# A change to a kernel

A Trainium2 kernel in raw Bass. Each change is traced through the code before it is run; then its result is given, and at the end why.

## The inputs

From the reference program:

~~~python
D_MODEL = 1024
BATCH = 1
SEQ = 256
DEPTH = 1
LRU_WIDTH = 512
LRU_BLOCKS = 8
LRU_BD = LRU_WIDTH // LRU_BLOCKS
LRU_C = 8.0
CONV_W = 4
DIFF_HEADS = 4
DIFF_HD = 64
DIFF_QBLK = 128
SWA_HEADS = 8
SWA_KV_HEADS = 2
SWA_GROUP = SWA_HEADS // SWA_KV_HEADS
SWA_HD = 64
WINDOW = 128
SWA_BLK = WINDOW
N_BRANCHES = 3
BRANCH_WIDTH = 512
REL_BUCKETS = 32
REL_MAX_DIST = 128
N_ATTN_HEADS = DIFF_HEADS + SWA_HEADS
N_EXPERTS = 32
TOP_K = 4
D_FF = 1024
SWIGLU_LIMIT = 7.0
SWIGLU_ALPHA = 1.702
MOE_BLK = 128
NORM_EPS = 1e-6
NEG_INF = -1e30
IN_SPLITS = (LRU_WIDTH, LRU_WIDTH,
             DIFF_HEADS * 2 * DIFF_HD, DIFF_HEADS * 2 * DIFF_HD, DIFF_HEADS * 2 * DIFF_HD,
             SWA_HEADS * SWA_HD, SWA_KV_HEADS * SWA_HD, SWA_KV_HEADS * SWA_HD,
             N_BRANCHES * D_MODEL)
IN_WIDTH = sum(IN_SPLITS)
MEM_LEN = 256
SSM_WIDTH = 512
SSM_GROUP = 16
SSM_GROUPS = SSM_WIDTH // SSM_GROUP
SSM_STATE = 64
DSA_HEADS = 8
DSA_HEAD_DIM = 64
IDX_HEADS = 4
IDX_DIM = 64
def setup_inputs(seed=0):
    out = dict(first_inputs(seed))
    for name, value in second_inputs(seed + 1).items():
        if name != "x":
            out[name + "_2"] = value
    return out
def setup_inputs(seed=0):
    import zlib
    import numpy as np
    out = dict(_drawn_inputs(seed))
    spreads = {}
    factors = {'norm_mix': 3.009,
     'lru_ba': 8.0,
     'lru_bx': 8.0,
     'diff_qnorm': 3.5,
     'diff_knorm': 8.0,
     'diff_subln': 3.221,
     'swa_qnorm': 6.079,
     'swa_knorm': 4.982,
     'swa_sinks': 5.72,
     'b1': 4.225,
     'b2': 5.015,
     'g_mem_2': 8.0,
     'lam_re_2': 200.0,
     'c_re_2': 175.616,
     'g_q_2': 30.292,
     'g_k_2': 28.281,
     'g_qm_2': 8.0,
     'g_km_2': 8.0,
     'b_expert_2': 34.092,
     'lam_im_2': 64.0,
     'log_dt_2': 64.0,
     'b_re_2': 64.0,
     'b_im_2': 64.0,
     'c_im_2': 64.0,
     'w_glu_2': 4.536,
     'g_ffn_2': 6.79,
     'b_group_2': 8.0}
    for name, (base, spread) in spreads.items():
        noise = np.random.default_rng([zlib.crc32(name.encode()), seed]).standard_normal(out[name].shape)
        drawn = base * np.exp(spread * noise) if base else spread * noise
        out[name] = jnp.asarray(drawn.astype(out[name].dtype))
    for name, factor in factors.items():
        out[name] = (out[name] * factor).astype(out[name].dtype)
    return out
~~~

## The kernel

This version passes the check below. Parts that the changes do not touch are left out, as marked.

~~~python
import math
from contextlib import ExitStack
import numpy as np
import concourse.bass as bass
from concourse import mybir
ALU = mybir.AluOpType
ACT = mybir.ActivationFunctionType
F32 = mybir.dt.float32
I32 = mybir.dt.int32
AX = mybir.AxisListType.X
NSLOT = 7
SLOT = 4096
NEG = -1.0e30
LOW = -3.0e38
NE = 32
# ... lines 16 to 21 left out
ALL = (0, 1, 2, 3, 4, 5, 6, 7)
# ... lines 23 to 44 left out
        self.e, self.sem, self.n, self.met = e, sem, 0, {}
    def wait_ge(self, sem, value):
        if self.met.get(id(sem), 0) < value:
            self.e.wait_ge(sem, value)
            self.met[id(sem)] = value
# ... lines 50 to 57 left out
    def mark(self):
        return (self.sem, self.n)
def bc(ap, axis, shape):
    return ap.unsqueeze(axis).to_broadcast(shape)
def kpn(w):
    return w.rearrange("(k p) n -> p k n", p=128)
# ... lines 64 to 72 left out
def build(nc, a, out, ctx):
    sem = lambda name: ctx.enter_context(nc.semaphore(name))
    s_pe, s_act, s_dve, s_pool = (sem(n) for n in ("s_pe", "s_act", "s_dve", "s_pool"))
# ... lines 76 to 78 left out
        sem(n) for n in ("s_rt", "s_b1", "s_b2", "s_pos", "s_ssm", "s_bc", "s_r2", "s_out"))
# ... lines 80 to 85 left out
    psum = ctx.enter_context(nc.psum_tensor("ps", [128, 4096], F32))
    banks = [psum[:, 512 * i:512 * i + 512] for i in range(8)]
    gd = nc.dram_tensor("bias_rows", (12, 384), F32).ap()
    pe, act, dve, pool, got, wts, slot, bank = (Marks(0) for _ in range(8))
    read = Marks((s_pe, 0))
    tables = (pe, act, dve, pool, got, wts, slot, bank, read)
    def A(off, *shape, part=None):
        n = int(np.prod(shape))
        return cut(ar[:, off:off + n] if part is None else ar[part[0]:part[1], off:off + n], shape)
    def RG_(i, off, *shape):
        n = int(np.prod(shape))
        return cut(ring[:, i * SLOT + off:i * SLOT + off + n], shape)
    def ps(*name):
        return banks[bank[name if len(name) > 1 else name[0]]]
# ... lines 100 to 104 left out
    XV, XNV, YV = A(X, 2, 1024), A(XN, 2, 1024), A(Y, 2, 1024)
    HV = A(HT, 8, 256)
    GM, GF = A(GMo, 1024), A(GFo, 1024)
    KMT, VM = A(KMTo, 4, 256), A(VMo, 2, 512)
    ident, j8, ones, iota, upper = (A(CST + 128 * i, 128) for i in range(5))
    VC = A(VCo, 128)
    CMB, RK, CO_, CNI = A(COL, 2, 32), A(COL + 64, 2, 32), A(COL + 128, 2, 32), A(COL + 192, 32)
# ... lines 112 to 120 left out
    A1, A2, cc, sp, spt, halfb = cols(8), cols(8), cols(8), cols(4), cols(4), cols(8)
# ... lines 122 to 126 left out
    FLG = [small[:, 100 + 2 * i:102 + 2 * i] for i in range(2)]
    rows, row_at = {}, [0]
# ... lines 129 to 141 left out
        rows[name] = row_at[0]
# ... lines 143 to 165 left out
    MEMT = A(Y, 8, 256)
# ... lines 167 to 177 stand in the diff
    CT, SEL = A(10256, 256, part=(0, 32)), A(10512, 2, 32)
    AT = [A(2048 * i, 8, 256) for i in range(2)]
    TMP = [[A(4096 + 768 * i + 256 * j, 256) for j in range(3)] for i in range(2)]
    B1P = A(6144, 2048, part=(0, 32))
    OD2, OM, OSS, QMT = A(6144, 4, 256), A(7168, 4, 256), A(8192, 4, 256), A(9216, 4, 256)
    PT_TMP = 6144
# ... lines 184 to 188 left out
    TAB = ring[:, 4 * SLOT:6 * SLOT].rearrange("p (j f n) -> p j f n", j=16, f=2)
# ... lines 190 to 202 left out
    MSK, RL, VAL, SCO = A(GMo + 960, 2, 256), A(8192, 4, 256), A(GMo + 1472, 256), A(GMo + 1728, 256)
    KD, KID = A(GMo + 1472, 2, 128), A(GMo + 1728, 2, 128)
    NJ = A(7168, 2048)
    W36, B36 = A(9216, 8, 36), A(9504, 36)
# ... lines 207 to 212 left out
    HALF = lambda h: slice(512 * h, 512 * h + 512)
    TB = lambda tb: slice(128 * tb, 128 * tb + 128)
    def fetcher(q, sems, done, tag=()):
        held, turn, count = [None] * NSLOT, {}, [0] * NSLOT
        def fetch(name, src, *shape, lane):
            k = turn.get(lane, 0)
            turn[lane] = k + 1
            i = lane[k % len(lane)]
            if held[i] is not None:
                q.wait_ge(done, pe[("free",) + held[i]])
            q.e.dma_start(RG_(i, 0, *shape), src).then_inc(sems[i], 16)
            count[i] += 16
            held[i] = tag + name
            slot[tag + name], wts[tag + name] = i, count[i]
        return fetch
    def sync(q):
        fetch = fetcher(q, s_w, s_pe)
# ... lines 230 to 237 left out
        for name, c0, n in (("xr", 0, 512), ("gr", 512, 512), ("dq", 1024, 512), ("dk", 1536, 512),
                            ("dv", 2048, 512), ("sq", 2560, 512), ("skv", 3072, 256)):
# ... lines 240 to 245 left out
        for h in range(2):
            fetch(("wo", 1, h), kpn(a["w_out"][0])[:, :, HALF(h)], 8, 512, lane=d1)
# ... lines 248 to 259 stand in the diff
            fetch((name,), w_in2[:, :, c0:c0 + n], 8, n, lane=d2)
# ... lines 261 to 263 left out
        for n in (2, 1, 0):
            for h in range(2):
                fetch(("up", n, h), kpn((a["w_up_ssm_2"], a["w_up_dsa_2"], a["w_up_mem_2"])[n][0])[:, :, HALF(h)],
                      4, 512, lane=d2)
# ... lines 268 to 279 stand in the diff
            q.e.dma_start(out[0, 128 * tb:128 * tb + 128, :], XV[:, tb, :]).then_inc(s_out, 16)
        q.wait_ge(s_out, 32)
    class Tensor:
        def __init__(self, t, sems, tag=()):
            self.t, self.sems, self.tag, self.held, self.turn = t, sems, tag, {}, {}
        def claim(self, *name, lane=ALL):
            name = name if len(name) > 1 else name[0]
            k = self.turn.get(lane, 0)
            self.turn[lane] = k + 1
            i = lane[k % len(lane)]
            if i in self.held:
                self.t.wait_ge(*read[self.held[i]])
            self.held[i] = name
            bank[name] = i
            return banks[i]
        def weights(self, *name):
            name = self.tag + name
            self.t.wait_ge(self.sems[slot[name]], wts[name])
            return slot[name]
        def free(self, *name):
            pe[("free",) + self.tag + name] = self.t.n
        def sums(self, o, pairs):
# ... lines 302 to 312 stand in the diff
        tensor_start(t, w)
# ... lines 314 to 319 left out
    def tensor_start(t, w):
# ... lines 321 to 328 left out
        def ada(p, h):
            i = w.weights("ada", p, h)
            W = RG_(i, 0, 8, 512)
# ... lines 332 to 384 left out
    def tensor_features(t, w, name, src=None):
        for k in range(8):
            b = w.claim(name, k)
            for tb in range(2):
                ins = t.e.transpose(b[:, TB(tb)], (XNV if src is None else src)[:, tb, TB(k)], ident)
            pe[name, k] = t(ins)
    def proj_f(t, w, name):
        W = RG_(w.weights(name), 0, 8, 512)
# ... lines 393 to 397 left out
        W = RG_(w.weights(name), 0, 8, n)
        for tb in range(2):
# ... lines 400 to 403 left out
        c, tb, half = i // 4, i // 2 % 2, i % 2
        if half == 0:
            w.claim("gate", blk, c, tb, lane=FILL)
        W = RG_(w.weights("gate", blk, c), 0, 8, 512)
# ... lines 408 to 495 left out
    def tensor_merge(t, w, blk, name, srcs, order):
        for n in order:
            t.wait_ge(s_dve, dve["branch", blk, n])
            for h in range(2):
                W = RG_(w.weights(name, n, h), 0, 4, 512)
# ... lines 501 to 507 left out
    def tensor_out(t, w, blk):
# ... lines 509 to 511 left out
        W = [RG_(w.weights("wo", blk, h), 0, 8, 512) for h in range(2)]
        for tb in range(2):
            for h in range(2):
                b = w.claim("wo", blk, tb, h)
                pe["wo", blk, tb, h] = w.sums(b[:, :], [(MT[:, k, TB(tb)], W[h][:, k, :]) for k in range(8)])
# ... lines 517 to 522 stand in the diff
        for tb in range(2):
            pe["rt", m, tb] = w.sums(b[:, 64 * tb:64 * tb + n], [(HV[:, k, TB(tb)], W[:, k, :]) for k in range(8)])
        for k in range(0, 8, 2):
# ... lines 526 to 532 stand in the diff
        w.sums(b[:, 0:32], [(upper, SEL[:, 0, :])])
        w.sums(b[:, 32:64], [(upper, SEL[:, 1, :]), (ones, SEL[:, 0, :])])
        pe["rk", m] = w.sums(b[:, 64:96], [(ones, SEL[:, 0, :]), (ones, SEL[:, 1, :])])
# ... lines 536 to 543 stand in the diff
            b = w.claim("hg", m, u, h, lane=lane)
            for k in range(4):
                pe["hg", m, u, h, k] = w.sums(b[:, TB(k)], [(XNV[:, tb, TB(4 * h + k)], SB[u % 2][:, tb, :])
# ... lines 547 to 556 stand in the diff
        tensor_features(t, w, "h2")
# ... lines 558 to 561 left out
        for tb in range(2):
# ... lines 563 to 566 left out
        for tb in range(2):
# ... lines 568 to 571 left out
        t.wait_ge(s_dve, dve["flag", 1])
# ... lines 573 to 629 stand in the diff
        tensor_features(t, w, "h3")
# ... lines 631 to 639 left out
        for i in range(2):
# ... lines 641 to 646 left out
            t.wait_ge(s_bc, got["bc"])
# ... lines 648 to 729 left out
        t.wait_ge(s_act, act["yg"])
        W = RG_(w.weights("glu"), 0, 4, 512)
# ... lines 732 to 737 left out
    def tensor_moe2(t, w):
        e = t.e
# ... lines 740 to 778 stand in the diff
    class Region:
        def __init__(self, q, m, sem_):
# ... lines 781 to 783 left out
            flag = FLG[m - 1][0:1, 0:1].bitcast(I32)
            q.wait_ge(s_dve, dve["flag", m])
# ... lines 786 to 790 left out
        def __exit__(self, *exc):
            if exc[0] is None:
                p_pe, p_act, p_dve, _ = past_sems[self.m - 1]
# ... lines 794 to 796 left out
    def sync_past1(q):
        p_pe, p_act, p_dve, p_w = past_sems[0]
# ... lines 799 to 806 left out
    def sync_past2(q):
        p_pe, p_act, p_dve, p_w = past_sems[1]
        with Region(q, 2, None) as r:
            fetch = fetcher(r, p_w, p_pe, ("past2",))
# ... lines 811 to 815 left out
    def down(t, w, m, x, nk, name):
        for h in range(2):
            W = RG_(w.weights(name, x, h), 0, nk, 512)
# ... lines 819 to 822 left out
    def tensor_past1(t):
        pe["end", 1] = t.n
        p_pe, p_act, p_dve, p_w = past_sems[0]
        with Region(t, 1, p_pe) as r:
            w = Tensor(r, p_w, ("past1",))
            tensor_features(r, w, "ph")
            r.wait_ge(p_dve, dve["ph"])
            r.wait_ge(s_pb, 16)
            for x in range(NE):
                for s in range(4):
                    W = RG_(w.weights("w1", x, s), 0, 8, 512)
                    for f in range(2):
                        b = w.claim("p1", x, 2 * s + f)
                        for par in range(2):
                            c0 = 256 * f + par
# ... lines 838 to 843 left out
                r.wait_ge(p_dve, dve["pa", 1, x])
                down(r, w, 1, x, 8, "w2")
            pe["past", 1] = r.n
    def tensor_past2(t):
        pe["end", 2] = t.n
        p_pe, p_act, p_dve, p_w = past_sems[1]
        with Region(t, 2, p_pe) as r:
            w = Tensor(r, p_w, ("past2",))
            for x in range(NE):
                for f in range(4):
                    W = [RG_(w.weights(nm, x), 0, 8, 512) for nm in ("w_gate_2", "w_up_2")]
# ... lines 855 to 860 left out
                r.wait_ge(p_dve, dve["pa", 2, x])
# ... lines 862 to 872 left out
    def vector_past1(q):
        dve["end", 1] = q.n
        p_pe, p_act, p_dve, p_w = past_sems[0]
        with Region(q, 1, p_dve) as v:
            for k in range(8):
                v.wait_ge(p_pe, pe["ph", k])
                n = v(v.own.tensor_copy(HV[:, k, :], ps("ph", k)[:, 0:256]))
                read["ph", k] = v.mark()
            dve["ph"] = n
            for x in range(NE):
                for f in range(8):
                    glu, lin, sg = TMP[f % 2]
# ... lines 885 to 897 left out
    def vector_past2(q):
        dve["end", 2] = q.n
        p_pe, p_act, p_dve, p_w = past_sems[1]
# ... lines 901 to 915 left out
    def scalar_past1(q):
        act["end", 1] = q.n
        p_pe, p_act, p_dve, p_w = past_sems[0]
        with Region(q, 1, p_act) as s:
            for x in range(NE):
                for f in range(8):
                    s.wait_ge(p_dve, dve["pglu", x, f])
# ... lines 923 to 926 left out
        p_pe, p_act, p_dve, p_w = past_sems[1]
# ... lines 928 to 944 left out
        for tb in range(2):
# ... lines 946 to 950 left out
        for tb in range(2):
# ... lines 952 to 963 left out
    def turned_v(v, name, dst, n, gain, after=None):
# ... lines 965 to 981 left out
        v(v.own.scalar_tensor_tensor(out=cc, in0=cc, scalar=1.0, in1=vcol("c", 0, 8), op0=ALU.add, op1=ALU.mult))
# ... lines 983 to 1033 left out
        for A_, nm, p in ((A1, "norm_mix", 0), (A2, "norm_ffn", 1)):
# ... lines 1035 to 1077 left out
        v(v.own.scalar_tensor_tensor(out=XR, in0=XR, scalar=1.0, in1=bc(sp, 2, [128, 4, 256]),
                                     op0=ALU.add, op1=ALU.mult))
        dve["rg"] = v.n
        v(v.own.scalar_tensor_tensor(out=XC, in0=IG, scalar=1.0, in1=XC, op0=ALU.add, op1=ALU.mult))
        v.wait_ge(s_act, act["aa"])
        v(v.own.tensor_tensor(IG, AA, AA, ALU.mult))
        dve["mult"] = v(v.own.scalar_tensor_tensor(out=XR, in0=IG, scalar=1.0, in1=XR, op0=ALU.add, op1=ALU.mult))
# ... lines 1085 to 1155 left out
        for tb in range(2):
# ... lines 1157 to 1179 left out
    def vector_ranks(v, m, cap):
        v(v.own.tensor_scalar(SEL, CMB, 0.0, None, ALU.not_equal))
        dve["sel", m] = v.n
        v.wait_ge(s_pe, pe["rk", m])
        b = ps("rk", m)
        rk = b[:, 0:64].rearrange("p (b n) -> p b n", b=2)
        v(v.own.tensor_scalar(CO_, rk, float(cap), None, ALU.is_ge))
        v(v.own.tensor_tensor(CO_, CO_, CMB, ALU.mult))
        v(v.own.scalar_tensor_tensor(out=RK, in0=rk, scalar=1.0, in1=SEL, op0=ALU.add, op1=ALU.mult))
        v(v.own.tensor_scalar(RK, RK, -1.0, None, ALU.add))
        if m == 1:
            v(v.own.tensor_copy(CNI.bitcast(I32), b[:, 64:96]))
        F = FLG[m - 1]
        v(v.own.tensor_reduce(F[:, 0:1], b[:, 64:96], AX, ALU.max))
# ... lines 1194 to 1218 stand in the diff
        v(v.own.reciprocal(rx, ssx))
        dve["xn2"] = scaled_rows(v, XNV, XV, rx)
# ... lines 1221 to 1227 left out
        for tb in range(2):
            v(v.own.max(TOP[:, tb, :], E[:, tb, :]))
        dve["nm", 1] = v(v.own.tensor_scalar(NM, TOP[:, :, 0], -1.0, None, ALU.mult))
        v(v.own.memset(TOP[:, :, 4:8], LOW))
        for tb in range(2):
# ... lines 1233 to 1235 left out
        v(v.own.tensor_tensor(CMB, CMB, E2[:, :, 0:32], ALU.mult))
        v(v.own.tensor_reduce(SM, CMB, AX, ALU.add))
# ... lines 1238 to 1244 stand in the diff
        for tb in range(2):
            for h in range(2):
                v.wait_ge(s_pe, pe["y0", tb, h])
# ... lines 1248 to 1275 stand in the diff
        v(v.own.tensor_scalar(k, k, MAGIC, None, ALU.add))
# ... lines 1277 to 1280 left out
    def vector_dense2(v):
        for tb in range(2):
# ... lines 1283 to 1305 left out
        own = KD
        v(v.own.tensor_tensor(own, PR.rearrange("p (b q) -> p b q", b=2), bc(ident, 1, [128, 2, 128]), ALU.mult))
        v(v.own.tensor_reduce(POS, own, AX, ALU.add))
        for tb in range(2):
# ... lines 1310 to 1360 left out
        w1, w2 = (NJ[:, 896 * i:896 * i + 896].rearrange("p (b h w) -> p b h w", b=2, w=32) for i in range(2))
# ... lines 1362 to 1430 left out
        for c in range(4):
# ... lines 1432 to 1447 left out
            C, S = TAB[:, js, 0, :], TAB[:, js, 1, :]
# ... lines 1449 to 1460 left out
        for tb in range(2):
# ... lines 1462 to 1466 left out
    def vector_moe2(v):
# ... lines 1468 to 1480 left out
        for tb in range(2):
            v(v.own.max(T8[:, tb, :], E16[:, tb, :]))
        dve["nm", 2] = v(v.own.tensor_scalar(NM, T8[:, :, 0], -1.0, None, ALU.mult))
        v(v.own.memset(T8[:, :, 1:8], LOW))
        for tb in range(2):
# ... lines 1486 to 1492 left out
        for tb in range(2):
            v(v.own.max(T8[:, tb, :], E40[:, tb, :]))
        v.wait_ge(s_act, act["gg"])
        dve["nm", 3] = v(v.own.tensor_scalar(NM, T8[:, :, 0], -1.0, None, ALU.mult))
        v(v.own.reciprocal(GG, GS2))
        v(v.own.memset(T8[:, :, 2:8], LOW))
        for tb in range(2):
# ... lines 1500 to 1503 left out
        v(v.own.tensor_reduce(GS2, EX, AX, ALU.add))
# ... lines 1505 to 1529 stand in the diff
        scalar_moe1(s)
# ... lines 1531 to 1538 left out
        for tb in range(2):
            n = s(s.own.activation(junk[:, tb, :], src[:, tb, :], ACT.Square, accum_out=ss[:, tb:tb + 1]))
        act["sq", name] = n
    def scalar_start(s):
# ... lines 1543 to 1554 left out
        for name, src, n in vecs:
            width = 64 if name in ("dqn", "dkn", "sqn", "skn") else 128
            for o in range(0, 128, width):
                e.dma_start(VR[rows[name]:rows[name] + n, o:o + width], src).then_inc(s_vr, 16)
# ... lines 1559 to 1562 left out
        for W, nm in ((WA, "lru_wa"), (WX, "lru_wx")):
            for hf in range(2):
                r = slice(64 * hf, 64 * hf + 64)
                e.dma_start(W[r, :, r], a[nm][0].rearrange("(c h) i j -> h i c j", h=2)[hf]).then_inc(s_wa, 16)
# ... lines 1567 to 1570 left out
        e.dma_start(WR1, kpn(a["w_router"][0])).then_inc(s_rt, 16)
# ... lines 1572 to 1579 left out
        s(s.own.activation(spt, spt, ACT.Exp, scale=-1.0))
# ... lines 1581 to 1598 left out
        for tb in range(2):
# ... lines 1600 to 1604 left out
        c, tb = g // 2, g % 2
# ... lines 1606 to 1634 left out
    def scalar_dense1(s):
# ... lines 1636 to 1655 left out
        for tb in range(2):
# ... lines 1657 to 1681 left out
        for tb in range(2):
# ... lines 1683 to 1691 left out
            k += 16
# ... lines 1693 to 1708 stand in the diff
            if u > 1:
                s.wait_ge(s_pe, l1(u - 2))
# ... lines 1711 to 1714 left out
    def scalar_moe1(s):
        scalar_again(s, 1)
        s.e.dma_start(B1R, a["b1"][0]).then_inc(s_b1, 16)
        s.wait_ge(s_dve, dve["nm", 1])
# ... lines 1719 to 1753 stand in the diff
            s.wait_ge(s_dve, dve["x2", tb])
            n = s(s.own.activation(XNV[:, tb, :], XV[:, tb, :], ACT.Square, accum_out=ssx[:, tb:tb + 1]))
# ... lines 1756 to 1765 left out
        for C, nm in ((CR, "c_re_2"), (CI, "c_im_2")):
# ... lines 1767 to 1792 left out
        for tb in range(2):
# ... lines 1794 to 1832 left out
        e.dma_start(W36[:, :, 0:4], kpn(a["w_group_2"][0])).then_inc(s_r2, 16)
        e.dma_start(W36[:, :, 4:36], kpn(a["w_expert_2"][0])).then_inc(s_r2, 16)
# ... lines 1835 to 1842 left out
        for f in range(4):
            s.wait_ge(s_pe, pe["glu", f])
            n = s(s.own.activation(SGT[:, f, :], ps("glu", f)[:, 0:256], ACT.Sigmoid))
# ... lines 1846 to 1848 left out
        for tb in range(2):
# ... lines 1850 to 1853 left out
    def scalar_moe2(s):
        scalar_again(s, 2)
        s.wait_ge(s_dve, dve["nm", 2])
        for tb in range(2):
# ... lines 1858 to 1860 left out
        s.wait_ge(s_dve, dve["nm", 3])
        for tb in range(2):
            n = s(s.own.activation(EX[:, tb, :], E40[:, tb, 0:32], ACT.Exp, bias=NM[:, tb:tb + 1]))
# ... lines 1864 to 1875 stand in the diff
                s.wait_ge(s_pe, pe["l2_2", u - 2, 1])
            act["at2", u] = s(s.own.activation(ATB[u % 2][:, 0:4, :],
# ... lines 1878 to 1887 stand in the diff
# ... lines 1888 to 1896 left out
        while n < 256:
            c0, s0, c1, s1 = (TAB[:, :, f, k:k + 1] for k in (n - 1, 1) for f in range(2))
# ... lines 1899 to 1921 left out
    block = ctx.enter_context(nc.Block())
# ... lines 1923 to 1978 left out
~~~

## The check

Each version is built for the chip and then run in the instruction-level simulator with its race detector on. The run must end, and the outputs must be finite and agree with the reference within bounds. A version can fail by a data race, a semaphore race, a deadlock, NaN or inf, wrong values, a read of memory that it has not written, or a refusal by the build. The simulator fills memory that was never written with NaN and refuses most reads of bytes that still belong to an earlier tile.

## Change 1, to the kernel above

~~~diff
--- before.py
+++ after.py
@@ -167,11 +167,12 @@
     OTMP = [A(HT + 512 * i, 512) for i in range(2)]
     HGB = [A(1024 * i, 8, 128) for i in range(2)]
     ATB = [A(2048 + 1024 * i, 8, 128) for i in range(2)]
-    ACB, YGB = A(4096, 4, 256), A(5120, 1024)
-    SB = [A(6144 + 256 * i, 2, 128) for i in range(2)]
-    SWB = A(6656, 2, 128)
-    SWT = [A(6912 + 256 * i, 256) for i in range(2)]
-    TM = [A(7424 + 768 * i, 768) for i in range(2)]
+    ACB, YG_ = A(4096, 4, 256), [A(5120 + 1024 * i, 1024) for i in range(2)]
+    SB = [A(7168 + 256 * i, 2, 128) for i in range(2)]
+    SWB = A(7680, 2, 2, 128)
+    SWT = [A(8192 + 512 * i, 2, 256) for i in range(2)]
+    TM = [A(9216 + 768 * i, 768) for i in range(2)]
+    AC2 = A(4096, 512)
     B1R = A(HT, 2048, part=(0, 32))
     L, E, E2 = A(10000, 2, 32), A(10064, 2, 40), A(10144, 2, 40)
     TOP, NM, SM = A(10224, 2, 8), A(10240, 2), A(10242, 2)
@@ -248,12 +249,13 @@
         q.wait_ge(s_pe, pe["br", 1, 1, 1])
         q.wait_ge(s_dve, dve["od"])
         for u in range(NE):
-            w1, w2 = kpn(a["w1"][0, u]), kpn(a["w2"][0, u])
-            for j in range(2):
-                for h in range(2):
-                    fetch(("w1", u, j, h), w1[:, :, HALF(2 * h + j)], 8, 512, lane=(0, 1, 2, 3, 4, 5, 6))
-            for h in range(2):
-                fetch(("w2", u, h), w2[:, :, HALF(h)], 8, 512, lane=(0, 1, 2, 3, 4, 5, 6))
+            w1, w2 = a["w1"][0, u], a["w2"][0, u]
+            for c in range(4):
+                fetch(("w1", u, c), w1[256 * c:256 * c + 256, :].rearrange("(p r) n -> p r n", r=2), 2, 2048,
+                      lane=ALL[:7])
+            for g in range(2):
+                fetch(("w2", u, g), w2[512 * g:512 * g + 512, :].rearrange("(s p r) n -> p s r n", s=2, r=2),
+                      2, 2, 1024, lane=ALL[:7])
         sync_past1(q)
         d2 = (0, 1, 2)
         for name, c0, n in (("u", 0, 512), ("q2", 512, 512), ("kqi", 1024, 452), ("qm", 1476, 512)):
@@ -268,12 +270,11 @@
         for h in range(2):
             fetch(("wo", 2, h), kpn(a["w_out_2"][0])[:, :, HALF(h)], 8, 512, lane=d2)
         q.wait_ge(s_pe, pe["up", 0, 1, 1])
-        for u in range(NE // 2):
-            for nm in ("w_gate_2", "w_up_2"):
-                for i in range(2):
-                    fetch((nm, u, i), kpn(a[nm][0, 2 * u + i]), 8, 512, lane=(3, 4, 5, 6, 0, 1, 2))
-            for i in range(2):
-                fetch(("w_down_2", u, i), kpn(a["w_down_2"][0, 2 * u + i]), 4, 1024, lane=(3, 4, 5, 6, 0, 1, 2))
+        for u in range(NE // 4):
+            for nm, r in (("w_gate_2", 8), ("w_up_2", 8), ("w_down_2", 4)):
+                for i in range(4):
+                    fetch((nm, u, i), a[nm][0, 4 * u + i].rearrange("(p r) n -> p r n", r=r), r, SLOT // r,
+                          lane=(3, 4, 5, 6, 0, 1, 2))
         sync_past2(q)
         for tb in range(2):
             q.wait_ge(s_dve, dve["out", tb])
@@ -302,11 +303,10 @@
             for i, (l, r) in enumerate(pairs):
                 ins = self.t.e.matmul(o, l, r, start=(i == 0), stop=(i == len(pairs) - 1))
             return self.t(ins)
-        def halves(self, outs, pairs):
-            n = len(pairs[0])
-            for i in range(n):
-                for h in range(2):
-                    ins = self.t.e.matmul(outs[h], pairs[h][i][0], pairs[h][i][1], start=(i == 0), stop=(i == n - 1))
+        def quarters(self, b, steps):
+            for k, four in enumerate(steps):
+                for i, (l, r) in enumerate(four):
+                    ins = self.t.e.matmul(b[32 * i:32 * i + 32, :], l, r, start=(k == 0), stop=(k == len(steps) - 1))
             return ins
     def tensor(t):
         w = Tensor(t, s_w)
@@ -517,6 +517,16 @@
                 if tb == 1:
                     w.free("wo", blk, h)
     TL1, TL2, HL, YL = (4, 5, 6), (3, 4, 5), (0, 1, 2), (6, 7)
+    flag = lambda u: CNI.bitcast(I32)[0:1, u:u + 1]
+    def either(q, u, limit, body):
+        n, met = q.n, dict(q.met)
+        count = q.e.value_load(flag(u))
+        with q.e.If(count > limit):
+            body()
+        q.met = met
+        with q.e.Else():
+            q.e.wait_ge(q.sem, n)
+            q.e.nop().then_inc(q.sem, q.n - n)
     def tensor_route(t, w, m, W, n, cap):
         b = w.claim("rt", m)
         t.wait_ge((s_rt, s_r2)[m - 1], got["rt", m])
@@ -526,7 +536,7 @@
             b = w.claim("rows", m, k)
             for i in range(2):
                 for tb in range(2):
-                    ins = t.e.transpose(b[:, TB(2 * i + tb)], HV[:, k + i, TB(tb)], ident)
+                    ins = t.e.transpose(b[:, TB(2 * tb + i)], HV[:, k + i, TB(tb)], ident)
             pe["rows", m, k] = t(ins)
         t.wait_ge(s_dve, dve["sel", m])
         b = w.claim("rk", m)
@@ -536,8 +546,9 @@
     def gather(t, w, m, u, lane):
         b = w.claim("swt", m, u, lane=lane)
         t.wait_ge(s_dve, dve["sel", m, u])
-        for tb in range(2):
-            ins = t.e.transpose(b[:, TB(tb)], SWB[:, tb, :], ident)
+        for i in range(2 if m == 1 else 1):
+            for tb in range(2):
+                ins = t.e.transpose(b[:, TB(2 * i + tb)], SWB[:, i, tb, :], ident)
         pe["swt", m, u] = t(ins)
         t.wait_ge(s_act, act["rows", m])
         for h in range(2):
@@ -547,10 +558,14 @@
                                                            for tb in range(2)])
     def spread(t, w, m, u, lane):
         t.wait_ge(s_act, act["yg", m, u])
-        for tb in range(2):
-            for h in range(2):
-                b = w.claim("sp", m, u, tb, h, lane=lane)
-                pe["sp", m, u, tb, h] = w.sums(b[:, :], [(SWT[u % 2][:, TB(tb)], YGB[:, HALF(h)])])
+        def block(i):
+            for tb in range(2):
+                for h in range(2):
+                    b = w.claim("sp", m, u, i, tb, h, lane=lane)
+                    pe["sp", m, u, i, tb, h] = w.sums(b[:, :], [(SWT[u % 2][:, i, TB(tb)], YG_[i][:, HALF(h)])])
+        block(0)
+        if m == 1:
+            either(t, u, 64, lambda: block(1))
     def tensor_moe1(t, w):
         e = t.e
         t.wait_ge(s_dve, dve["xn2"])
@@ -573,57 +588,71 @@
         t.wait_ge(s_b1, 16)
         gather(t, w, 1, 0, TL1)
         for u in range(NE):
-            flag = CNI.bitcast(I32)[0:1, u:u + 1]
             HG, AT_ = HGB[u % 2], ATB[u % 2]
-            pick = ident[0:32, u:u + 1].to_broadcast([32, 64])
+            pick = ident[0:32, u:u + 1].to_broadcast([32, 32])
             t.wait_ge(s_act, act["hg", 1, u])
-            for j in range(2):
-                W = [RG_(w.weights("w1", u, j, h), 0, 8, 512) for h in range(2)]
-                for blk in range(2):
-                    b = w.claim("l1", u, j, blk, lane=(2 * j + blk,))
-                    terms = lambda: w.halves([b[64 * h:64 * h + 64, :] for h in range(2)],
-                                             [[(pick, B1R[:, HALF(2 * h + j)])] +
-                                              [(HG[:, k, 64 * blk:64 * blk + 64], W[h][:, k, :]) for k in range(8)]
-                                              for h in range(2)])
-                    if blk == 0:
-                        pe["l1", u, j, 0] = t(terms())
-                    else:
-                        pe["l1", u, j, 1] = tensor_wide(t, flag, terms)
-                for h in range(2):
-                    w.free("w1", u, j, h)
-            def turn_act(j):
-                t.wait_ge(s_dve, dve["ac", u, j, 1])
-                b = w.claim("at", u, j, lane=TL1)
-                for blk in range(2):
-                    for i in range(2):
-                        ins = e.transpose(b[:, TB(2 * blk + i)], ACB[:, 2 * j + blk, TB(i)], ident)
-                pe["at", u, j] = t(ins)
-            turn_act(0)
+            def layer1(b, n, arrive):
+                W = []
+                steps = [[(pick, B1R[:, HALF(s)]) for s in range(4)]]
+                for c in range(4):
+                    W.append(RG_(slot["w1", u, c], 0, 2, 2048))
+                    steps += [[(HG[:, 2 * c + r, 32 * n:32 * n + 32], W[c][:, r, HALF(s)]) for s in range(4)]
+                              for r in range(2)]
+                for k, four in enumerate(steps):
+                    if arrive and k % 2:
+                        w.weights("w1", u, k // 2)
+                    for s, (l, r) in enumerate(four):
+                        ins = e.matmul(b[32 * s:32 * s + 32, :], l, r, start=(k == 0), stop=(k == 8))
+                return ins
+            def layer2(b, n, arrive):
+                for s in range(4):
+                    if arrive and s % 2 == 0:
+                        w.weights("w2", u, s // 2)
+                    W = RG_(slot["w2", u, s // 2], 0, 2, 2, 1024)
+                    for h in range(2):
+                        for r in range(2):
+                            ins = e.matmul(b[64 * h + 32 * r:64 * h + 32 * r + 32, :],
+                                           AT_[:, 2 * s + r, 32 * n:32 * n + 32], W[:, s % 2, r, HALF(h)],
+                                           start=(s == 0), stop=(s == 3))
+                return ins
+            def more(layer, b):
+                count = e.value_load(flag(u))
+                with e.If(count > 32):
+                    with e.If(count > 64):
+                        layer(b[1], 2, False)
+                        with e.If(count > 96):
+                            layer(b[2], 3, False)
+                    layer(b[0], 1, False).then_inc(s_pe, 1)
+                with e.Else():
+                    e.wait_ge(s_pe, t.n)
+                    e.nop().then_inc(s_pe, 1)
+                t.n += 1
+                return t.n
+            pe["l1", u, 0] = t(layer1(w.claim("l1", u, 0, lane=(0,)), 0, True))
+            pe["l1x", u] = more(layer1, [w.claim("l1", u, n, lane=(n,)) for n in (1, 2, 3)])
+            for c in range(4):
+                w.free("w1", u, c)
             if u > 0:
                 spread(t, w, 1, u - 1, TL1)
-            turn_act(1)
+            def turn_act(k, passes):
+                b = w.claim("at", u, k, lane=TL1)
+                t.wait_ge(s_dve, dve["ac", u, passes[-1]])
+                for i, n in enumerate(passes):
+                    for r in range(2):
+                        ins = e.transpose(b[:, TB(2 * i + r)], ACB[:, n, TB(r)], ident)
+                pe["at", u, k] = t(ins)
+            turn_act(0, (0,))
             if u + 1 < NE:
                 gather(t, w, 1, u + 1, TL1)
-            W = [RG_(w.weights("w2", u, h), 0, 8, 512) for h in range(2)]
-            t.wait_ge(s_act, act["at", u, 1])
-            for blk in range(2):
-                b = w.claim("l2", u, blk, lane=(7,) if blk == 0 else (3,))
-                terms = lambda: w.halves([b[64 * h:64 * h + 64, :] for h in range(2)],
-                                         [[(AT_[:, k, 64 * blk:64 * blk + 64], W[h][:, k, :]) for k in range(8)]
-                                          for h in range(2)])
-                pe["l2", u, blk] = t(terms()) if blk == 0 else tensor_wide(t, flag, terms)
-            for h in range(2):
-                w.free("w2", u, h)
+            turn_act(1, (1,))
+            turn_act(2, (2, 3))
+            t.wait_ge(s_act, act["at", u, 0])
+            pe["l2", u, 0] = t(layer2(w.claim("l2", u, 0, lane=(7,)), 0, True))
+            t.wait_ge(s_act, act["at", u, 2])
+            pe["l2x", u] = more(layer2, [w.claim("l2", u, n, lane=(n,)) for n in (1, 2, 3)])
+            for g in range(2):
+                w.free("w2", u, g)
         spread(t, w, 1, NE - 1, TL1)
-    def tensor_wide(t, flag, terms):
-        count = t.e.value_load(flag)
-        with t.e.If(count > 64):
-            terms().then_inc(s_pe, 1)
-        with t.e.Else():
-            t.e.wait_ge(s_pe, t.n)
-            t.e.nop().then_inc(s_pe, 1)
-        t.n += 1
-        return t.n
     def tensor_dense2(t, w):
         e = t.e
         t.wait_ge(s_dve, dve["xn3"])
@@ -740,39 +769,37 @@
         t.wait_ge(s_dve, dve["xn4"])
         tensor_features(t, w, "h4")
         t.wait_ge(s_dve, dve["h4"])
-        tensor_route(t, w, 2, W36, 36, 64)
+        tensor_route(t, w, 2, W36, 36, 32)
         gather(t, w, 2, 0, TL2)
-        for u in range(NE // 2):
+        for u in range(NE // 4):
             HG, AT_ = HGB[u % 2], ATB[u % 2]
+            rows = [slice(32 * i, 32 * i + 32) for i in range(4)]
             t.wait_ge(s_act, act["hg", 2, u])
             for nm in ("w_gate_2", "w_up_2"):
-                W = [RG_(w.weights(nm, u, i), 0, 8, 512) for i in range(2)]
+                W = [RG_(w.weights(nm, u, i), 0, 8, 512) for i in range(4)]
                 b = w.claim(nm, u, lane=HL)
-                pe[nm, u] = t(w.halves([b[64 * i:64 * i + 64, :] for i in range(2)],
-                                       [[(HG[:, k, 64 * i:64 * i + 64], W[i][:, k, :]) for k in range(8)]
-                                        for i in range(2)]))
-                for i in range(2):
+                pe[nm, u] = t(w.quarters(b, [[(HG[:, r, rows[i]], W[i][:, r, :]) for i in range(4)]
+                                             for r in range(8)]))
+                for i in range(4):
                     w.free(nm, u, i)
             if u > 0:
                 spread(t, w, 2, u - 1, TL2)
-            if u + 1 < NE // 2:
+            if u + 1 < NE // 4:
                 gather(t, w, 2, u + 1, TL2)
             t.wait_ge(s_dve, dve["ac2", u])
             b = w.claim("at2", u, lane=TL2)
-            ac = ACB[:, 0:2, :].rearrange("p a b -> p (a b)")
-            for f in range(4):
-                ins = e.transpose(b[:, TB(f)], ac[:, TB(f)], ident)
+            for r in range(4):
+                ins = e.transpose(b[:, TB(r)], AC2[:, TB(r)], ident)
             pe["at2", u] = t(ins)
-            W = [RG_(w.weights("w_down_2", u, i), 0, 4, 1024) for i in range(2)]
+            W = [RG_(w.weights("w_down_2", u, i), 0, 4, 1024) for i in range(4)]
             t.wait_ge(s_act, act["at2", u])
             for h in range(2):
                 b = w.claim("l2_2", u, h, lane=YL)
-                pe["l2_2", u, h] = t(w.halves([b[64 * i:64 * i + 64, :] for i in range(2)],
-                                              [[(AT_[:, k, 64 * i:64 * i + 64], W[i][:, k, HALF(h)])
-                                                for k in range(4)] for i in range(2)]))
-            for i in range(2):
+                pe["l2_2", u, h] = t(w.quarters(b, [[(AT_[:, r, rows[i]], W[i][:, r, HALF(h)]) for i in range(4)]
+                                                    for r in range(4)]))
+            for i in range(4):
                 w.free("w_down_2", u, i)
-        spread(t, w, 2, NE // 2 - 1, TL2)
+        spread(t, w, 2, NE // 4 - 1, TL2)
     def settle(q, m):
         for s, table in ((s_pe, pe), (s_act, act), (s_dve, dve)):
             q.wait_ge(s, table["end", m])
@@ -1194,25 +1221,38 @@
         read["rk", m] = v.mark()
         v(v.own.tensor_scalar(F[:, 1:2], F[:, 0:1], float(cap), None, ALU.is_gt))
         dve["flag", m] = v(v.own.tensor_copy(F[:, 0:1].bitcast(I32), F[:, 1:2]))
-    def vector_select(v, m, u, parts):
+    def vector_select(v, m, u):
         if u > 1:
             v.wait_ge(s_pe, pe["hg", m, u - 2, 1, 3])
         if u > 0:
             v.wait_ge(s_pe, pe["swt", m, u - 1])
-        for tb in range(2):
-            for x, c0, n in parts:
-                v(v.own.tensor_scalar(SB[u % 2][:, tb, c0:c0 + n], iota[:, 0:n], RK[:, tb, x:x + 1], None,
-                                      ALU.is_equal))
-                k = v(v.own.tensor_scalar(SWB[:, tb, c0:c0 + n], iota[:, 0:n], RK[:, tb, x:x + 1],
-                                          CMB[:, tb, x:x + 1], ALU.is_equal, ALU.mult))
+        if m == 1:
+            v(v.own.tensor_tensor(SB[u % 2], bc(iota, 1, [128, 2, 128]), RK[:, :, u:u + 1].to_broadcast([128, 2, 128]),
+                                  ALU.is_equal))
+            for i in range(2):
+                for tb in range(2):
+                    twice = bc(SB[u % 2][:, tb, 64 * i:64 * i + 64].rearrange("p (n s) -> p n s", n=2), 2,
+                               [128, 2, 2, 32])
+                    k = v(v.own.tensor_scalar(SWB[:, i, tb, :].rearrange("p (n d s) -> p n d s", n=2, d=2), twice,
+                                              CMB[:, tb, u:u + 1], None, ALU.mult))
+        else:
+            four = [z[:, :, 4 * u:4 * u + 4].unsqueeze(3).to_broadcast([128, 2, 4, 32]) for z in (RK, CMB)]
+            S = SB[u % 2].rearrange("p b (x s) -> p b x s", x=4)
+            v(v.own.tensor_tensor(S, iota[:, 0:32].unsqueeze(1).unsqueeze(1).to_broadcast([128, 2, 4, 32]), four[0],
+                                  ALU.is_equal))
+            k = v(v.own.tensor_tensor(SWB[:, 0].rearrange("p b (x s) -> p b x s", x=4), S, four[1], ALU.mult))
         dve["sel", m, u] = k
     def vector_spread(v, m, u):
-        for tb in range(2):
-            for h in range(2):
-                v.wait_ge(s_pe, pe["sp", m, u, tb, h])
-                o = YV[:, tb, HALF(h)]
-                v(v.own.tensor_tensor(o, ps("sp", m, u, tb, h)[:, :], o, ALU.add))
-                read["sp", m, u, tb, h] = v.mark()
+        def block(i):
+            for tb in range(2):
+                for h in range(2):
+                    v.wait_ge(s_pe, pe["sp", m, u, i, tb, h])
+                    o = YV[:, tb, HALF(h)]
+                    v(v.own.tensor_tensor(o, ps("sp", m, u, i, tb, h)[:, :], o, ALU.add))
+                    read["sp", m, u, i, tb, h] = v.mark()
+        block(0)
+        if m == 1:
+            either(v, u, 64, lambda: block(1))
     def vector_moe1(v):
         v.wait_ge(s_act, act["sq", "x1"])
         mean_root(v, ssx, 1024.0, "x1")
@@ -1238,7 +1278,7 @@
         v(v.own.reciprocal(SM, SM))
         dve["cmb", 1] = v(v.own.tensor_tensor(CMB, CMB, bc(SM, 2, [128, 2, 32]), ALU.mult))
         vector_ranks(v, 1, 128)
-        vector_select(v, 1, 0, [(0, 0, 128)])
+        vector_select(v, 1, 0)
         v.wait_ge(s_pe, pe["ct"])
         dve["ct"] = v(v.own.tensor_copy(CT, ps("ct")[0:32, 0:256]))
         read["ct"] = v.mark()
@@ -1248,28 +1288,29 @@
                 v(v.own.tensor_copy(YV[:, tb, HALF(h)], ps("y0", tb, h)[:, :]))
                 read["y0", tb, h] = v.mark()
         v.wait_ge(s_act, act["rows", 1])
-        for i in (1, 3):
+        for i in (1, 2, 3):
             dve_n = v(v.own.memset(banks[i][:, :], 0.0))
         dve["banks"] = dve_n
         for u in range(NE):
-            for j in range(2):
-                for blk in range(2):
-                    M = TM[blk]
-                    glu, lin, sg = (M[:, 256 * i:256 * i + 256] for i in range(3))
-                    b = ps("l1", u, j, blk)
-                    v.wait_ge(s_pe, pe["l1", u, j, blk])
-                    dve["glu", u, j, blk] = v(v.own.tensor_scalar(glu, b[:, 0:512:2], 7.0, None, ALU.min))
-                    v(v.own.tensor_scalar(lin, b[:, 1:512:2], 7.0, -7.0, ALU.min, ALU.max))
-                    read["l1", u, j, blk] = v.mark()
-                    v(v.own.scalar_tensor_tensor(out=lin, in0=lin, scalar=1.0, in1=glu, op0=ALU.add, op1=ALU.mult))
-                    v.wait_ge(s_act, act["sg", u, j, blk])
-                    if u > 0:
-                        v.wait_ge(s_pe, pe["at", u - 1, j])
-                    dve["ac", u, j, blk] = v(v.own.tensor_tensor(ACB[:, 2 * j + blk, :], lin, sg, ALU.mult))
+            for n in range(4):
+                M = TM[n % 2]
+                glu, lin, sg = (M[:, 256 * i:256 * i + 256] for i in range(3))
+                b = ps("l1", u, n)
+                v.wait_ge(s_pe, pe["l1", u, 0] if n == 0 else pe["l1x", u])
+                dve["glu", u, n] = v(v.own.tensor_scalar(glu, b[:, 0:512:2], 7.0, None, ALU.min))
+                v(v.own.tensor_scalar(lin, b[:, 1:512:2], 7.0, -7.0, ALU.min, ALU.max))
+                read["l1", u, n] = v.mark()
+                v(v.own.scalar_tensor_tensor(out=lin, in0=lin, scalar=1.0, in1=glu, op0=ALU.add, op1=ALU.mult))
+                v.wait_ge(s_act, act["sg", u, n])
+                if u > 0:
+                    v.wait_ge(s_pe, pe["at", u - 1, (0, 1, 2, 2)[n]])
+                o = ACB[:, n, :].rearrange("p (r q) -> p q r", r=2)
+                dve["ac", u, n] = v(v.own.tensor_tensor(o, lin.rearrange("p (q r) -> p q r", r=2),
+                                                        sg.rearrange("p (q r) -> p q r", r=2), ALU.mult))
+                if n == 0 and u + 1 < NE:
+                    vector_select(v, 1, u + 1)
             if u > 0:
                 vector_spread(v, 1, u - 1)
-            if u + 1 < NE:
-                vector_select(v, 1, u + 1, [(u + 1, 0, 128)])
         vector_spread(v, 1, NE - 1)
     def vector_angles(v, ang, k):
         v(v.own.tensor_scalar(k, ang, 1.0 / TWO_PI, None, ALU.mult))
@@ -1505,25 +1546,26 @@
         v(v.own.reciprocal(GS2, GS2))
         v(v.own.tensor_tensor(GS2, GS2, GG, ALU.mult))
         dve["cmb", 2] = v(v.own.tensor_tensor(CMB, EX, bc(GS2, 2, [128, 2, 32]), ALU.mult))
-        vector_ranks(v, 2, 64)
-        parts = lambda u: [(2 * u, 0, 64), (2 * u + 1, 64, 64)]
-        vector_select(v, 2, 0, parts(0))
+        vector_ranks(v, 2, 32)
+        vector_select(v, 2, 0)
         v(v.own.memset(YV, 0.0))
-        for u in range(NE // 2):
-            sg, ac = TM[0][:, 0:512], ACB[:, 0:2, :].rearrange("p a b -> p (a b)")
+        for u in range(NE // 4):
+            sg = TM[0][:, 0:512]
             v.wait_ge(s_act, act["sg2", u])
             v(v.own.tensor_tensor(sg, ps("w_gate_2", u)[:, :], sg, ALU.mult))
             read["w_gate_2", u] = v.mark()
+            if u + 1 < NE // 4:
+                vector_select(v, 2, u + 1)
             v.wait_ge(s_pe, pe["w_up_2", u])
             if u > 0:
                 v.wait_ge(s_pe, pe["at2", u - 1])
-            dve["ac2", u] = v(v.own.tensor_tensor(ac, ps("w_up_2", u)[:, :], sg, ALU.mult))
+            dve["ac2", u] = v(v.own.tensor_tensor(
+                AC2.rearrange("p (r q) -> p q r", r=4), ps("w_up_2", u).rearrange("p (q r) -> p q r", r=4),
+                sg.rearrange("p (q r) -> p q r", r=4), ALU.mult))
             read["w_up_2", u] = v.mark()
             if u > 0:
                 vector_spread(v, 2, u - 1)
-            if u + 1 < NE // 2:
-                vector_select(v, 2, u + 1, parts(u + 1))
-        vector_spread(v, 2, NE // 2 - 1)
+        vector_spread(v, 2, NE // 4 - 1)
     def scalar(s):
         scalar_start(s)
         scalar_dense1(s)
@@ -1693,16 +1735,23 @@
         got["pos"] = k
     def scalar_again(s, m):
         for k in range(0, 8, 2):
+            b = ps("rows", m, k)
             s.wait_ge(s_pe, pe["rows", m, k])
-            n = s(s.own.activation(XNV[:, :, TB(k).start:TB(k).start + 256].rearrange("p b (i d) -> p i b d", i=2),
-                                   ps("rows", m, k)[:, :].rearrange("p (i b d) -> p i b d", i=2, b=2), ACT.Copy))
+            if m == 1:
+                o = XNV[:, :, 128 * k:128 * k + 256].rearrange("p b (r q) -> p b q r", r=2)
+                n = s(s.own.activation(o, b.rearrange("p (b q r) -> p b q r", b=2, r=2), ACT.Copy))
+            else:
+                o = XNV.rearrange("p b (r q) -> p b q r", r=8)[:, :, 16 * k:16 * k + 32, :]
+                n = s(s.own.activation(o, b.rearrange("p (b q r) -> p b q r", b=2, r=8), ACT.Copy))
             read["rows", m, k] = s.mark()
         act["rows", m] = n
     def scalar_gather(s, m, u, l1):
         s.wait_ge(s_pe, pe["swt", m, u])
+        n = 3 - m
         if u > 1:
-            s.wait_ge(s_pe, pe["sp", m, u - 2, 1, 1])
-        s(s.own.activation(SWT[u % 2], ps("swt", m, u)[:, 0:256], ACT.Copy))
+            s.wait_ge(s_pe, pe["sp", m, u - 2, n - 1, 1, 1])
+        s(s.own.activation(SWT[u % 2][:, 0:n, :], ps("swt", m, u)[:, 0:256 * n].rearrange("p (i q) -> p i q", i=n),
+                           ACT.Copy))
         read["swt", m, u] = s.mark()
         for h in range(2):
             s.wait_ge(s_pe, pe["hg", m, u, h, 3])
@@ -1719,35 +1768,38 @@
         for tb in range(2):
             n = s(s.own.activation(CMB[:, tb, :], E[:, tb, 0:32], ACT.Exp, bias=NM[:, tb:tb + 1]))
         act["cmb", 1] = n
-        l1 = lambda u: pe["l1", u, 1, 1]
+        l1 = lambda u: pe["l1x", u]
         scalar_gather(s, 1, 0, l1)
         for u in range(NE):
-            for j in range(2):
-                for blk in range(2):
-                    s.wait_ge(s_dve, dve["glu", u, j, blk])
-                    act["sg", u, j, blk] = s(s.own.activation(TM[blk][:, 512:768], TM[blk][:, 0:256], ACT.Sigmoid,
-                                                              scale=1.702))
-            for j in range(2):
-                s.wait_ge(s_pe, pe["at", u, j])
-                if u > 1:
-                    s.wait_ge(s_pe, pe["l2", u - 2, 1])
-                for blk in range(2):
-                    o = ATB[u % 2].rearrange("p (h j i) s -> p j i h s", h=2, j=2)[:, j, :, :, 64 * blk:64 * blk + 64]
-                    n = s(s.own.activation(o, ps("at", u, j)[:, 256 * blk:256 * blk + 256].rearrange(
-                        "p (i h s) -> p i h s", i=2, h=2), ACT.Copy))
-                read["at", u, j] = s.mark()
-                act["at", u, j] = n
+            for n in range(4):
+                M = TM[n % 2]
+                s.wait_ge(s_dve, dve["glu", u, n])
+                act["sg", u, n] = s(s.own.activation(M[:, 512:768], M[:, 0:256], ACT.Sigmoid, scale=1.702))
+                if n == 0:
+                    turned_act(s, u, 0, (0,))
             if u + 1 < NE:
                 scalar_gather(s, 1, u + 1, l1)
+            turned_act(s, u, 1, (1,))
+            turned_act(s, u, 2, (2, 3))
             if u > 0:
-                s.wait_ge(s_pe, pe["sp", 1, u - 1, 1, 1])
-            for blk in range(2):
-                s.wait_ge(s_pe, pe["l2", u, blk])
+                s.wait_ge(s_pe, pe["sp", 1, u - 1, 1, 1, 1])
+            for n in range(4):
+                s.wait_ge(s_pe, pe["l2", u, 0] if n == 0 else pe["l2x", u])
                 for h in range(2):
-                    n = s(s.own.activation(YGB[64 * blk:64 * blk + 64, HALF(h)],
-                                           ps("l2", u, blk)[64 * h:64 * h + 64, :], ACT.Copy))
-                read["l2", u, blk] = s.mark()
-            act["yg", 1, u] = n
+                    k = s(s.own.activation(YG_[n // 2][64 * (n % 2):64 * (n % 2) + 64, HALF(h)],
+                                           ps("l2", u, n)[64 * h:64 * h + 64, :], ACT.Copy))
+                read["l2", u, n] = s.mark()
+            act["yg", 1, u] = k
+    def turned_act(s, u, k, passes):
+        s.wait_ge(s_pe, pe["at", u, k])
+        if u > 1:
+            s.wait_ge(s_pe, pe["l2x", u - 2])
+        for i, n in enumerate(passes):
+            o = ATB[u % 2].rearrange("p (s r) n -> p r s n", s=4)[:, :, :, 32 * n:32 * n + 32]
+            m = s(s.own.activation(o, ps("at", u, k)[:, 256 * i:256 * i + 256].rearrange(
+                "p (r s n) -> p r s n", r=2, s=4), ACT.Copy))
+        read["at", u, k] = s.mark()
+        act["at", u, k] = m
     def scalar_dense2(s):
         e = s.e
         for tb in range(2):
@@ -1864,12 +1916,12 @@
         act["ex"] = n
         l1 = lambda u: pe["w_up_2", u]
         scalar_gather(s, 2, 0, l1)
-        for u in range(NE // 2):
+        for u in range(NE // 4):
             s.wait_ge(s_pe, pe["w_gate_2", u])
             if u > 0:
                 s.wait_ge(s_dve, dve["ac2", u - 1])
             act["sg2", u] = s(s.own.activation(TM[0][:, 0:512], ps("w_gate_2", u)[:, :], ACT.Sigmoid))
-            if u + 1 < NE // 2:
+            if u + 1 < NE // 4:
                 scalar_gather(s, 2, u + 1, l1)
             s.wait_ge(s_pe, pe["at2", u])
             if u > 1:
@@ -1878,10 +1930,10 @@
                                                ps("at2", u)[:, :].rearrange("p (f s) -> p f s", f=4), ACT.Copy))
             read["at2", u] = s.mark()
             if u > 0:
-                s.wait_ge(s_pe, pe["sp", 2, u - 1, 1, 1])
+                s.wait_ge(s_pe, pe["sp", 2, u - 1, 0, 1, 1])
             for h in range(2):
                 s.wait_ge(s_pe, pe["l2_2", u, h])
-                n = s(s.own.activation(YGB[:, HALF(h)], ps("l2_2", u, h)[:, :], ACT.Copy))
+                n = s(s.own.activation(YG_[0][:, HALF(h)], ps("l2_2", u, h)[:, :], ACT.Copy))
                 read["l2_2", u, h] = s.mark()
             act["yg", 2, u] = n
     def gpsimd(g):
~~~

### Trace

1. Hunks in order.
 - Layout: SB, SWB, SWT, TM move; YG_ is two; AC2 is new, on ACB.
 - sync, MoE 1: `w1` as four row chunks, `w2` as two, ring slots 0..6.
 - sync, MoE 2: four experts per trip, 12 fetches.
 - `halves` becomes `quarters`: four 32-partition outputs in one bank.
 - `flag` and `either`: conditional bodies with an Else that pads the semaphore.
 - `rows`, `gather`, `spread`: new column order; a second block only when count > 64.
 - tensor_moe1: `layer1`, `layer2`, `more`, banks 0..3 and 7, three `turn_act`s.
 - tensor_moe2: 32-row quarters.
 - vector_select, vector_spread, vector_moe1, vector_moe2.
 - scalar_again, scalar_gather, scalar_moe1 with `turned_act`, scalar_moe2.

2. Layout. YG_ ends at 7168, SB at 7680, SWB at 8192, SWT at 9216, TM at 9216+1536 = 10752. TM[1] starts at 9984 and covers L, E, E2, TOP, NM, SM, CT and SEL. Is any still live? TM[1] is first written at u=0, n=1. By then Vector has read the `y0` banks (so PE has read CT), used `SM` for CMB, and the `rk` product that reads SEL is done. In MoE 2 only TM[0][:, 0:512] is used, up to 9728. The overlap closes.

3. Ring. MoE 1 still makes 6 fetches per expert over seven slots; MoE 2 makes 12 per trip. In the first MoE 2 trip gate takes 3,4,5,6, up takes 0,1,2,3, and the slot-3 fetch waits for gate 0 to be freed, which PE does after the gate product alone. No circular wait arises there.

4. Index maps. MoE 1 weights hold row 256c+2p+r. scalar_again puts feature 128k+2q+r at column 128k+128r+q, so block 2c+r matches. ACB holds activation 256s+2q+r at r·128+q, and ATB block 2s+r meets `w2` row 256s+2p+r. Layer 2 leaves the r partial sums on rows 64h+32r, and SWB repeats each weight over d=2, so the spread adds both. For MoE 2, row 8p+r meets XNV block r with q from 16k. Values agree.

5. Quarters. Outputs start at partitions 0, 32, 64 and 96, and each opens its own quadrant. The Trainium skill's PSUM page gives zero regions as bank times quadrant, so one start does not clear another quarter. Skipped passes read banks 1, 2, 3, which the memset fills; stale data is finite and its SWT rows are zero.

6. `either`. With n the count before the body, the Else waits for q.sem to reach n and adds q.n-n (4). `q.met` is restored, so waits skipped in the untaken branch are issued again later. PE and Vector read the same flag, so they take the same side. In `more` the single increment rides on the last matmul, and matmuls complete in program order by the skill's TensorE page. Counts close.

7. Wait order in MoE 1, u=0. PE: l1 pass 0, `more`, no spread, turn_act(0), gather(1), turn_act(1), turn_act(2), l2. Scalar: sg 0, `turned_act(s, u, 0, (0,))`, sg 1..3, gather(1), turns 1 and 2, l2 copies, `yg` 0. Vector: n=0, select(1), n=1..3. PE turn_act(0) needs only ac 0, which needs only sg 0. Trip 0 goes through.

8. Trip u=1. Does moving the first turn between sg 0 and sg 1 on Scalar conflict with anything PE does before it? PE's order is:
 `pe["l1x", u] = more(...)`
 `if u > 0: spread(t, w, 1, u - 1, TL1)`
 then `turn_act(0, (0,))`.
 So pe["at", 1, 0] comes after spread(0). Scalar's `turned_act` opens with `s.wait_ge(s_pe, pe["at", u, k])`, inside the pass loop, under `if n == 0`, before sg 1.

9. Can spread(0) finish without further help? `TL1` is (4, 5, 6): three banks. `block(0)` makes four claims, (tb, h) = (0,0), (0,1), (1,0), (1,1). With banks x, y, z in turn, the fourth claim returns to x, held by ("sp",1,0,0,0,0). claim then emits `self.t.wait_ge(*read[self.held[i]])`, and that mark is set in vector_spread by `read["sp", m, u, i, tb, h] = v.mark()` under the same name. So PE stops before its fourth spread product until Vector has added the first.

10. Where does Vector add it? `vector_spread(v, 1, u - 1)` stands after the whole `for n in range(4)` loop of u=1. Within that loop n=1 holds `v.wait_ge(s_act, act["sg", u, n])`, so Vector needs sg (1, 1), and likewise sg (1, 2) and (1, 3).

11. The chain at u=1:
 - PE waits, in the fourth spread claim, for Vector's first add of spread 0.
 - Vector waits at n=1 for act["sg", 1, 1].
 - Scalar, in program order, stands in turned_act(1, 0), waiting for pe["at", 1, 0].
 - pe["at", 1, 0] is behind the fourth spread claim on PE.
 The ring is closed. Could another increment of s_dve meet PE's wait? The mark counts Vector instructions and Vector cannot pass n=1. Could an Else pad help? block(0) is unconditional, so no flag value bypasses it. In the old order Scalar issued all four sigmoids before its first turn, and so Vector could reach its spread.

12. Does anything stop trip 1 being reached? `yg` 0 follows l2 of trip 0, and hg 1 follows gather(1); both are met in step 7. select(1) waits for swt 0, long done.

13. Remaining: MoE 2 has one `at2` turn with all sigmoids before it, and its spread uses TL2 = (3,4,5); Scalar's sg2 and Vector's ac2 do not depend on the spread, so Vector reaches its adds. No ring there. The new Vector and Scalar operands are tensors and broadcasts in SBUF or PSUM, which those engines may read.

14. Weighing: the maps, spaces and pads hold on the printed lines. The ring in step 11 does not depend on timing or routing counts: PE, Vector and Scalar should stand still in expert 1 of MoE 1. The forecast is a hang.

Verdict before the run: it deadlocks (chance of passing: 4 in 100).

### Result

The version deadlocked.

~~~text
DeadlockException: Deadlock detected!
simulate(): machine quiescent with 9 timeline(s) still parked — deadlock:
  Core 0: DVE waits for ACT, ACT waits for PE, PE waits for DVE.
  The program has branches, so an instruction said to be still to come may never run.
  Core 0: DVE is stuck at I-23672 (EventSemaphore, just before kernel.py:1308): s_act (Sem101) is 158 and must be >= 160. ACT I-31715 (Activation, kernel.py:1799) would add 1, but comes 1 instruction after I-31714, where ACT is stuck; 757 more instructions would add to it.
  Core 0: ACT is stuck at I-31714 (EventSemaphore, just before kernel.py:1799): s_pe (Sem100) is 230 and must be >= 236. PE I-2870 (Matmult, kernel.py:304) would add 1, but PE is stuck at it; 1158 more instructions would add to it.
  Core 0: PE is stuck at I-2870 (Matmult, kernel.py:304): s_dve (Sem102) is 355 and must be >= 365. DVE I-23673 (TensorTensor, kernel.py:1308) would add 1, but comes 1 instruction after I-23672, where DVE is stuck; 1376 more instructions would add to it.
  Core 0: PL is stuck at I-35083 (EventSemaphore, just before kernel.py:1942): s_dve (Sem102) is 355 and must be >= 1249. DVE I-23673 (TensorTensor, kernel.py:1308) would add 1, but comes 1 instruction after I-23672, where DVE is stuck; 1376 more instructions would add to it.
  Core 0: SP is stuck at I-145 (DMACopy, kernel.py:224): s_pe (Sem100) is 230 and must be >= 249. PE I-2870 (Matmult, kernel.py:304) would add 1, but PE is stuck at it; 1158 more instructions would add to it.
~~~

## Trying a fix

Step 11 of the trace found this ring. DVE lacks s_act 160, Scalar's sg (1, 1). ACT's 159th increment, in turned_act, needs s_pe 236, pe["at", 1, 0]. PE, at 230 in spread 0, needs s_dve 365, Vector's first add. SP and PL only queue behind.

~~~diff
--- before.py
+++ after.py
@@ -633,6 +633,4 @@
             for c in range(4):
                 w.free("w1", u, c)
-            if u > 0:
-                spread(t, w, 1, u - 1, TL1)
             def turn_act(k, passes):
                 b = w.claim("at", u, k, lane=TL1)
@@ -643,4 +641,6 @@
                 pe["at", u, k] = t(ins)
             turn_act(0, (0,))
+            if u > 0:
+                spread(t, w, 1, u - 1, TL1)
             if u + 1 < NE:
                 gather(t, w, 1, u + 1, TL1)
~~~

turn_act(0) now needs only ac 0 and a bank that Scalar emptied in the previous trip. Scalar then passes its early turn and issues sg 1 to 3, Vector reaches its adds, and the spread's fourth claim opens. Its third claim needs only Scalar's read of at 0. Counts are unchanged. Hidden risks remain: tensor_past1 transposes the permuted XNV, which matters if that region is taken, and the left-out lines must suit the new layout. Chance of passing: 85 in 100.

The patched version passed the check.

The pass confirms that moving the turn ahead of the spread opens the ring; nothing was run on a chip. The patch cures the fault with counts unchanged. It gives up an overlap: PE can no longer work on spread u-1 while pass 0's activation is awaited. It leaves `tensor_features(r, w, "ph")`, which reads the reordered XNV. Its weight loads are left out, so the printed code cannot show whether it needs mending, and the pass does not settle that path.

## Why change 1 failed

Each queue takes its waits in order, so what another engine needs must not stand behind a wait that can be met only after that engine has had it. Two orders kept to this before the change: PE ran `turn_act(0)` ahead of the spread, and Scalar issued all four sigmoids ahead of its first turn. The change reversed both. A chip would hang too, since these are real semaphore waits.

The trace in hindsight. The forecast was right. Steps 9 to 11 decided it: four claims on three banks, the late adds, and the turn placed before sg 1. Since trip 0 has no spread, a stop inside one shows that trip 0 went through, as steps 7 and 12 held. The failing run did not reach step 13's MoE 2; the patched version passed with those lines as they were. Step 14's "the maps, spaces and pads hold" did not cover `tensor_features(r, w, "ph")` in `tensor_past1`, which reads the XNV that `scalar_again` now reorders. Its weight fetches are left out and the change does not touch them, so whether the order still fits stays open; it does not if they load the rows in the order `kpn` gives. The patched version leaves that line alone, and it has no part in the ring.

To carry over. When a wait is moved earlier on one engine's queue, follow what the awaited engine must finish first. Where a producer claims more banks than its lane holds, check that the consumer's reads do not stand behind the moved wait while the work that meets it stands behind those claims.
